# A change to a kernel

A Trainium2 kernel in Tile for eight cores. Each change is traced through the code before it is run; then its result is given, and at the end why.

## The inputs

From the reference program:

~~~python
D_MODEL = 2048
BATCH = 1
SEQ = 512
DEPTH = 1
CHUNK = 64
QBLOCK = 128
FOX_HEADS = 16
FOX_HEAD_DIM = 64
FOX_WIDTH = FOX_HEADS * FOX_HEAD_DIM
MLA_HEADS = 8
MLA_NOPE_DIM = 128
MLA_ROPE_DIM = 64
MLA_V_DIM = 128
MLA_Q_LORA = 512
MLA_KV_LORA = 256
MLA_QK_DIM = MLA_NOPE_DIM + MLA_ROPE_DIM
MLA_WIDTH = MLA_HEADS * MLA_V_DIM
ROPE_THETA = 10000.0
D_FF = 4 * D_MODEL
LN_EPS = 1e-5
RMS_EPS = 1e-6
N_ADA = 6
IN_SPLITS = (3 * FOX_WIDTH, FOX_HEADS, MLA_Q_LORA, MLA_KV_LORA, MLA_ROPE_DIM, D_MODEL, D_MODEL)
D_IN = sum(IN_SPLITS)
kernel_name = 'hybrid_fox_mla_sqrelu_block'
_drawn_inputs = setup_float32
def setup_float32(seed: int = 0) -> dict:
    key = jax.random.key(0)
    ks = jax.random.split(key, 24)
    beta = (8.0 * DEPTH) ** -0.25
    f32 = jnp.float32
    def nrm(k, shape, fan_in, mult=1.0):
        return jax.random.normal(k, shape, f32) * (fan_in ** -0.5) * mult
    def gain(k, shape):
        return 1.0 + 0.02 * jax.random.normal(k, shape, f32)
    def bias(k, shape):
        return 0.02 * jax.random.normal(k, shape, f32)
    return {
        'x': jax.random.normal(ks[0], (BATCH, SEQ, D_MODEL), f32),
        'c': jax.random.normal(ks[1], (BATCH, D_MODEL), f32),
        'w_ada': nrm(ks[2], (DEPTH, D_MODEL, N_ADA * D_MODEL), D_MODEL),
        'b_ada': bias(ks[3], (DEPTH, N_ADA * D_MODEL)),
        'w_in': nrm(ks[4], (DEPTH, D_MODEL, D_IN), D_MODEL),
        'b_forget': jax.random.uniform(ks[5], (DEPTH, FOX_HEADS), f32, minval=1.0, maxval=5.0),
        'g_q_norm': gain(ks[6], (DEPTH, MLA_Q_LORA)),
        'w_q_up': nrm(ks[7], (DEPTH, MLA_Q_LORA, MLA_HEADS * MLA_QK_DIM), MLA_Q_LORA),
        'g_kv_norm': gain(ks[8], (DEPTH, MLA_KV_LORA)),
        'w_kv_up': nrm(ks[9], (DEPTH, MLA_KV_LORA, MLA_HEADS * (MLA_NOPE_DIM + MLA_V_DIM)), MLA_KV_LORA),
        'w_branch_fox': nrm(ks[10], (DEPTH, FOX_WIDTH, D_MODEL), FOX_WIDTH),
        'w_branch_mla': nrm(ks[11], (DEPTH, MLA_WIDTH, D_MODEL), MLA_WIDTH),
        'w_out': nrm(ks[12], (DEPTH, D_MODEL, D_MODEL), D_MODEL, beta),
        'ln1_g': gain(ks[13], (DEPTH, D_MODEL)),
        'ln1_b': bias(ks[14], (DEPTH, D_MODEL)),
        'w_mlp_up': nrm(ks[15], (DEPTH, D_MODEL, D_FF), D_MODEL),
        'w_mlp_down': nrm(ks[16], (DEPTH, D_FF, D_MODEL), D_FF, beta),
        'ln2_g': gain(ks[17], (DEPTH, D_MODEL)),
        'ln2_b': bias(ks[18], (DEPTH, D_MODEL)),
    }
def setup_float32(seed=0):
    import zlib
    import numpy as np
    out = dict(_drawn_inputs(seed))
    spreads = {}
    factors = {'g_q_norm': 8.0,
     'w_q_up': 3.512,
     'g_kv_norm': 8.0,
     'ln1_g': 2.758,
     'ln1_b': 2.81,
     'ln2_g': 2.83,
     'ln2_b': 2.843}
    for name, (base, spread) in spreads.items():
        noise = np.random.default_rng([zlib.crc32(name.encode()), seed]).standard_normal(out[name].shape)
        drawn = base * np.exp(spread * noise) if base else spread * noise
        out[name] = __import__('jax').numpy.asarray(drawn.astype(out[name].dtype))
    for name, factor in factors.items():
        out[name] = (out[name] * factor).astype(out[name].dtype)
    return out
def setup_inputs():
    return {k: jnp.asarray(v).astype(jnp.bfloat16) for k, v in setup_float32(0).items()}
~~~

## The kernel

This version passes the check below.

~~~python
import math
import numpy as np
import ml_dtypes
from concourse import bass, mybir
F32 = mybir.dt.float32
BF = mybir.dt.bfloat16
ACT = mybir.ActivationFunctionType
ALU = mybir.AluOpType
AX = mybir.AxisListType
GROUPS = [list(range(8))]
ALL = ("core_a", "core_b", "hbm")
P = 128
D = 2048
S = 512
ALPHA = 2.0 ** 0.25
LN_EPS = 1e-5
RMS_EPS = 1e-6
CW = 106
MLA_SCALE = 192.0 ** -0.5
def input_shard_spec():
    return {
        "x": (None, None, ALL),
        "w_q_up": (None, None, ALL),
        "w_kv_up": (None, None, ALL),
        "w_branch_fox": (None, None, ALL),
        "w_branch_mla": (None, None, ALL),
        "w_out": (None, None, ALL),
        "w_mlp_up": (None, None, ALL),
        "w_mlp_down": (None, ALL, None),
        "ln1_g": (None, ALL),
        "ln1_b": (None, ALL),
        "ln2_g": (None, ALL),
        "ln2_b": (None, ALL),
    }
def _const_tables():
    bf = ml_dtypes.bfloat16
    ident = np.eye(P, dtype=np.float32)
    q = np.arange(P)[:, None]
    k = np.arange(P)[None, :]
    mask_f = np.where(k <= q, 0.0, -1e30)
    mask_m = np.where(k // 64 <= q // 64, 0.0, -1e30)
    g = CW * np.arange(8)[:, None] + np.arange(P)[None, :]
    valid = np.arange(P)[None, :] < CW
    isq = ((g >= 16) & (g < 528) & valid).astype(np.float32)
    iskv = ((g >= 528) & (g < 784) & valid).astype(np.float32)
    mats = [ident, mask_f, mask_m]
    selrot = np.zeros((P, P), np.float32)
    for i in range(64):
        p = 528 + 256 + i - 7 * CW
        selrot[p, i] = 1.0
        if i >= 32:
            selrot[p, 64 + i - 32] = -1.0
        else:
            selrot[p, 64 + i + 32] = 1.0
    fold = np.tile(np.eye(64, dtype=np.float32), (2, 2))
    mats += [selrot, fold]
    pos = np.arange(S, dtype=np.float32)
    inv = (10000.0 ** (-np.arange(0, 64, 2, dtype=np.float32) / 64)).astype(np.float32)
    ang = inv[:, None] * pos[None, :]
    cos = np.concatenate([np.cos(ang)] * 2, 0)
    sin = np.concatenate([np.sin(ang)] * 2, 0)
    return (
        np.ascontiguousarray(np.stack(mats, 1)).astype(bf),
        np.concatenate([cos, sin], 0).astype(bf),
        np.eye(16, dtype=np.float32),
        np.ascontiguousarray(np.stack([isq.T, iskv.T], 2)[:CW]).astype(bf),
        np.ones((8 * CW,), bf),
    )
def kernel(tc, ins, outs):
    nc = tc.nc
    mats_np, tabs_np, eye16_np, own_np, one_np = _const_tables()
    mats_d = nc.inline_tensor(mats_np, name="mats")
    tabs_d = nc.inline_tensor(tabs_np, name="tabs")
    eye_d = nc.inline_tensor(eye16_np, name="eye16")
    own_d = nc.inline_tensor(own_np, name="own")
    one_d = nc.inline_tensor(one_np, name="onevec")
    gcat = nc.dram_tensor("gcat", [8 * CW], BF)
    out = outs[0]
    with tc.sbuf_pool(name="main", bufs=1) as MP, tc.psum_pool(name="ps", bufs=1) as PS:
        def ring(shape, dtype, name):
            return MP.tile(shape, dtype, name=name, tag="w", bufs=20)
        def vring(shape, dtype, name):
            return MP.tile(shape, dtype, name=name, tag="v", bufs=7)
        def gbuf(name):
            return MP.tile([P, 8, 512], BF, name=name, tag="g8", bufs=4)
        def t(shape, dtype, name, bufs=1, tag=None):
            return MP.tile(shape, dtype, name=name, tag=tag or name, bufs=bufs)
        def f2(shape, dtype, name):
            return MP.tile(shape, dtype, name=name, tag="f2", bufs=8)
        def psA(shape, dtype=F32, name="psa"):
            return PS.tile(shape, dtype, name=name, tag="A", bufs=4)
        def psS(shape, dtype=F32, name="pss"):
            return PS.tile(shape, dtype, name=name, tag="S", bufs=2)
        def psT(shape, dtype=BF, name="pst"):
            return PS.tile(shape, dtype, name=name, tag="T", bufs=2)
        def exchange(dst, src, stream=None, **kw):
            with tc.collective(replica_groups=GROUPS, shared_outs=[dst], sems=1, stream=stream) as cc:
                (recv,) = cc.sems
                inc = cc.remote_dma_broadcast_einops(dst, src, remote_sem=recv, **kw)
                cc.wait_inc(recv, inc, acquire=[dst])
        mm = nc.tensor.matmul
        V = nc.vector
        A = nc.scalar
        GP = nc.gpsimd
        EN = mybir.EngineType
        A.preload_act_table_set("natural_log_exp_and_others")
        pid = nc.sync.partition_id()
        paced = []
        def wload(dst, src, eng=None):
            d = (eng or nc.sync).dma_start(out=dst, in_=src)
            depth = 4 if len(paced) < 5 else 3 if len(paced) < 12 else 2
            if len(paced) >= depth:
                tc.add_manual_dep(d.ins, paced[-depth].ins.name,
                                  mybir.DependencyInfo(mybir.DependencyClass.Sync, mybir.DependencyReason.DATA), reason="paced load")
            paced.append(d)
            return d
        def load_ada(v):
            tiles = []
            src = ins["w_ada"][0, :, bass.ds(pid * 256 + v * D, 256)].rearrange("(p k) c -> p k c", k=16)
            for h in range(2):
                a = ring([P, 8, 256], BF, f"ada{v}_{h}")
                wload(a[:], src[:, 8 * h:8 * h + 8, :])
                tiles.append(a)
            return tiles
        held = {}
        def hold(name, inst):
            tc.add_manual_dep(held[name].ins, inst.ins.name,
                              mybir.DependencyInfo(mybir.DependencyClass.Sync, mybir.DependencyReason.DATA), reason="exchanges first")
        def load_win(col, width, name):
            wt = ring([P, 16, width], BF, name)
            held[name] = wload(wt[:], ins["w_in"][0, :, bass.ds(col, width)].rearrange("(k p) c -> p k c", p=P))
            return wt
        ada = {}
        ms_region = tc.manual_schedule(engines={EN.SP, EN.PE, EN.DVE, EN.Activation})
        ms_region.__enter__()
        mats = t([P, 5, P], BF, "mats_sb")
        A.dma_start(out=mats[:, 0:1, :], in_=mats_d[:, 0:1, :])
        ident = mats[:, 0, :]
        xo = t([P, 4, 256], BF, "xo")
        A.dma_start(out=xo[:], in_=ins["x"][0].rearrange("(b p) d -> p b d", p=P))
        cT = t([P, 16], BF, "cT")
        A.dma_start(out=cT[:], in_=ins["c"][0, :].rearrange("(p k) -> p k", p=P))
        rows = t([8, 256], BF, "rows")
        GP.dma_start(out=gcat[0:16], in_=one_d[0:16])
        GP.dma_start(out=gcat[784:848], in_=one_d[784:848])
        GP.dma_start(out=gcat[16:528], in_=ins["g_q_norm"][0, :])
        GP.dma_start(out=gcat[528:784], in_=ins["g_kv_norm"][0, :])
        ada[1] = load_ada(1)
        nc.sync.dma_start(out=rows[0:6, :], in_=ins["b_ada"][0].rearrange("(v d) -> v d", v=6)[:, bass.ds(pid * 256, 256)])
        nc.sync.dma_start(out=rows[6:7, :], in_=ins["ln1_g"][:, :])
        nc.sync.dma_start(out=rows[7:8, :], in_=ins["ln1_b"][:, :])
        wc = load_win(pid * CW + 3072, CW, "wc")
        bfor = t([16, 1], BF, "bfor")
        nc.sync.dma_start(out=bfor[:], in_=ins["b_forget"][0, :].unsqueeze(1))
        own = t([CW, 1, 2], BF, "own")
        nc.sync.dma_start(out=own[:], in_=own_d[:, bass.ds(pid, 1), :])
        gown = t([CW, 1], BF, "gown")
        nc.sync.dma_start(out=gown[:], in_=gcat[bass.ds(pid * CW, CW)].unsqueeze(1))
        onehot = t([P, 2], F32, "onehot")
        nc.sync.dma_start(out=onehot[64:80, :], in_=eye_d[:, bass.ds(pid * 2, 2)])
        nc.sync.dma_start(out=onehot[96:112, :], in_=eye_d[:, bass.ds(pid * 2, 2)])
        whi = vring([P, 16, CW], BF, "whi")
        wlo = vring([P, 16, CW], BF, "wlo")
        wk = load_win(pid * P + 1024, P, "wk")
        ada[0] = load_ada(0)
        wq = load_win(pid * P, P, "wq")
        wv = load_win(pid * P + 2048, P, "wv")
        nc.sync.dma_start(out=mats[:, 1:5, :], in_=mats_d[:, 1:5, :])
        ones_bf = t([P, P], BF, "ones_bf")
        V.memset(ones_bf[:], 1.0)
        epsc = t([P, 4], F32, "epsc")
        V.memset(epsc[:, 0:2], 0.0)
        V.memset(epsc[:, 2:4], LN_EPS / ALPHA ** 2 * D / 8)
        ones_row = f2([P, S], F32, "ones_row")
        V.memset(ones_row[:], 1.0)
        qa = [t([112, S], BF, f"qa{h}") for h in range(2)]
        ka = [t([112, S], BF, f"ka{h}") for h in range(2)]
        for h in range(2):
            GP.memset(qa[h][64:96, :], 0.0)
            GP.memset(ka[h][64:96, :], 0.0)
        wqu = t([P, 5, 256], BF, "wqu")
        wkv = t([P, 4, 256], BF, "wkv")
        GP.memset(wqu[:, 0, :], 0.0)
        GP.memset(wkv[:, 0, :], 0.0)
        GP.memset(wkv[:, 3, :], 0.0)
        th = t([P, 16], F32, "th")
        A.activation(th[:], cT[:], ACT.Exp, scale=-1.0)
        sc = t([P, 16], F32, "sc")
        V.tensor_scalar(out=sc[:], in0=th[:], scalar1=1e30, scalar2=1.0, op0=ALU.min, op1=ALU.add)
        V.reciprocal(sc[:], sc[:])
        V.tensor_tensor(out=sc[:], in0=sc[:], in1=cT[:], op=ALU.mult)
        scb = t([P, 16, 2], BF, "scb")
        V.tensor_copy(scb[:, :, 0], sc[:])
        V.tensor_tensor(out=scb[:, :, 1], in0=sc[:], in1=scb[:, :, 0], op=ALU.subtract)
        xt = t([P, 2, S], BF, "xt")
        xps = []
        for j in range(2):
            xp = psT([P, S], BF, "xp")
            for b in range(4):
                nc.tensor.transpose(out=xp[:, b * P:(b + 1) * P], in_=xo[:, b, j * P:(j + 1) * P], identity=ident)
            xps.append(xp)
        def mod_mm(vs):
            ps = psS([P, len(vs), 2, 2], F32, "modp")
            for i, v in enumerate(vs):
                for j in range(2):
                    for k in range(16):
                        mm(ps[:, i, j, :], ada[v][k // 8][:, k % 8, j * P:(j + 1) * P], scb[:, k, :], start=k == 0, stop=k == 15)
            return ps
        def mod_sum(ps, vs, name):
            sums = t([P, len(vs), 2], F32, name)
            V.tensor_reduce(out=sums[:], in_=ps[:], axis=AX.X, op=ALU.add)
            return sums
        def mod_cols(vs, name):
            return mod_sum(mod_mm(vs), vs, name)
        warm = psA([P, S], name="warm")
        def keep_warm(n):
            for i in range(n):
                mm(warm[:], ident, xo[:, 0:2, :].rearrange("p b d -> p (b d)"), start=True, stop=True)
        keep_warm(4)
        def send_mod(v, name):
            mps = mod_cols((v,), f"mod{v}")
            ms = t([P, 2], F32, f"ms{v}")
            last = V.scalar_tensor_tensor(out=ms[:], in0=mps[:, 0, :], scalar=float(v), in1=vec[:, :, v], op0=ALU.add, op1=ALU.add)
            g = t([P, 8, 2], F32, f"mg{v}")
            exchange(g[:], ms[:], stream="st", repeat="R p f -> S p R f")
            return g, last
        vps = psS([P, 2, 8], BF, "vps")
        for j in range(2):
            nc.tensor.transpose(out=vps[:, j, :], in_=rows[:, j * P:(j + 1) * P], identity=mats[0:8, 0, 0:8])
        vec = t([P, 2, 8], F32, "vec")
        V.tensor_copy(vec[:], vps[:])
        mgs, last = send_mod(1, "scale")
        xT = [gbuf(f"xT{j}") for j in range(2)]
        for i, (j, ts) in enumerate([(0, slice(0, 256)), (0, slice(256, S)), (1, slice(0, S))]):
            last = V.tensor_copy(xt[:, j, ts], xps[j][:, ts])
            exchange(xT[j][:, :, ts], xt[:, j, ts], stream=("h0", "h1", "d0")[i], repeat="R p f -> S p R f")
        hold("wk", last)
        keep_warm(7)
        pcs = [psA([P, 256], name="pc") for _ in range(2)]
        DTS = [2 * r + j for j in range(2) for r in range(8)]
        def c_part(j, h):
            for q in range(2):
                for e, w in enumerate((whi, wlo)):
                    for r in range(4 * q, 4 * q + 4):
                        dt = 2 * r + j
                        mm(pcs[h][0:CW, :], w[:, dt, :], xT[j][:, r, 256 * h:256 * h + 256], start=e + dt == 0, stop=e == 1 and dt == 15)
        uT = [vring([P, 4, S], BF, f"uT{j}") for j in range(4)]
        def U(dt):
            return uT[2 * (dt % 2) + dt // 8][:, dt // 2 % 4, :]
        def make_u(j):
            for r in range(8):
                dt = 2 * r + j
                s1 = mgs[:, r, j:j + 1]
                s2 = mgh[:, r, j:j + 1]
                if r % 3 < 2 and r < 7:
                    V.tensor_scalar(out=U(dt), in0=xT[j][:, r, :], scalar1=s1, scalar2=s2, op0=ALU.mult, op1=ALU.add)
                else:
                    A.activation(U(dt), xT[j][:, r, :], ACT.Identity, bias=s2, scale=s1)
        wss = {}
        def scale_w(w, name, quads=((0, 0), (0, 1), (1, 0), (1, 1)), act=()):
            if name not in wss:
                wss[name] = ring([P, 16, P], BF, name)
            for j, q in quads:
                ds4 = slice(8 * q + j, 8 * q + 8, 2)
                if (j, q) in act:
                    for r in range(4 * q, 4 * q + 4):
                        A.activation(wss[name][:, 2 * r + j, :], w[:, 2 * r + j, :], ACT.Copy, scale=mgs[:, r, j:j + 1])
                else:
                    V.tensor_tensor(out=wss[name][:, ds4, :], in0=w[:, ds4, :],
                                    in1=mgs[:, 4 * q:4 * q + 4, j:j + 1].broadcast_to([P, 4, P]), op=ALU.mult)
        def kq_part(p, name, a=0, b=16):
            for i in range(a, b):
                dt = DTS[i]
                mm(p[:], wss[name][:, dt, :], xT[dt % 2][:, dt // 2, :], start=i == 0, stop=i == 15)
        def shift_bias(w, n, name):
            bp = psS([P, 2], F32, name + "p")
            for dt in range(16):
                mm(bp[0:n, :], w[:, dt, :], shl[:, dt // 2, dt % 2, :], start=dt == 0, stop=dt == 15)
            b = t([n, 1], F32, name)
            V.tensor_reduce(out=b[:], in_=bp[0:n, :], axis=AX.X, op=ALU.add)
            return b
        def w_hi(j, r):
            A.activation(whi[:, 2 * r + j, :], wc[:, 2 * r + j, :], ACT.Copy, scale=mgs[:, r, j:j + 1])
        def w_lo(j, r):
            dt = 2 * r + j
            V.scalar_tensor_tensor(out=wlo[:, dt, :], in0=wc[:, dt, :], scalar=mgs[:, r, j:j + 1], in1=whi[:, dt, :],
                                   op0=ALU.mult, op1=ALU.subtract)
        V.tensor_tensor(out=whi[:, 0:8:2, :], in0=wc[:, 0:8:2, :], in1=mgs[:, 0:4, 0:1].broadcast_to([P, 4, CW]), op=ALU.mult)
        for j in range(2):
            for r in range(8):
                if j or r > 3:
                    w_hi(j, r)
                w_lo(j, r)
        gof = t([CW, 1], F32, "gof")
        V.tensor_copy(gof[:], gown[:])
        for j in range(2):
            for h in range(2):
                c_part(j, h)
        scale_w(wk, "wks")
        pk = psA([P, S], name="pk")
        kq_part(pk, "wks", 0, 8)
        mgh, last = send_mod(0, "shift")
        kq_part(pk, "wks", 8, 16)
        shl = t([P, 8, 2, 2], BF, "shl")
        V.tensor_copy(shl[:, :, :, 0], mgh[:])
        V.tensor_tensor(out=shl[:, :, :, 1], in0=mgh[:], in1=shl[:, :, :, 0], op=ALU.subtract)
        scale_w(wq, "wqs", ((0, 0), (0, 1)), ((0, 1),))
        cb = shift_bias(wc, CW, "cb")
        cv = f2([CW, S], F32, "cv")
        chi = t([CW, S], BF, "cs")
        csq = f2([CW, S], BF, "csq")
        for h in range(2):
            hs = slice(256 * h, 256 * h + 256)
            V.tensor_scalar(out=cv[:, hs], in0=pcs[h][0:CW, :], scalar1=cb[:], scalar2=gof[:], op0=ALU.add, op1=ALU.mult)
            chi_op = A.copy(chi[:, hs], cv[:, hs])
        for h in range(2):
            hs = slice(256 * h, 256 * h + 256)
            A.activation(csq[:, hs], pcs[h][0:CW, :], ACT.Square, bias=cb[:])
        cgh = gbuf("cgh")
        cgl = gbuf("cgl")
        exchange(cgh[0:CW], chi[:], stream="h0", repeat="R p f -> S p R f")
        scale_w(wq, "wqs", ((1, 0), (1, 1)))
        kb = shift_bias(wk, P, "kb")
        pq = psA([P, S], name="pq")
        kq_part(pq, "wqs")
        rsp = psS([P, 4, 2], F32, "rsp")
        for b in range(4):
            mm(rsp[:, b, :], csq[:, b * P:(b + 1) * P], own[:, 0, :], start=True, stop=True)
        scale_w(wv, "wvs")
        rss = t([P, 8], F32, "rss")
        V.tensor_copy(rss[:], rsp[:].rearrange("p a b -> p (a b)"))
        rsg = t([P, 8, 8], F32, "rsg")
        exchange(rsg[:], rss[:], stream="st", repeat="R p f -> S p R f")
        qb = shift_bias(wq, P, "qb")
        V.tensor_scalar(out=qb[:], in0=qb[:], scalar1=0.125, scalar2=None, op0=ALU.mult)
        pv = psA([P, 4, P], name="pv")
        for b in range(4):
            for i, dt in enumerate(DTS):
                mm(pv[:, b, :], xT[dt % 2][:, dt // 2, b * P:(b + 1) * P], wss["wvs"][:, dt, :], start=i == 0, stop=i == 15)
        make_u(0)
        FG = slice(64, 80)
        nbf = t([16, 1], F32, "nbf")
        V.tensor_scalar(out=nbf[:], in0=bfor[:], scalar1=-1.0, scalar2=None, op0=ALU.mult)
        fy = f2([P, S], F32, "fy")
        V.tensor_scalar(out=fy[FG], in0=cgh[0:16, 0, :], scalar1=-1.0, scalar2=nbf[:], op0=ALU.mult, op1=ALU.add)
        fa = f2([P, S], F32, "fa")
        A.activation(fa[FG], fy[FG], ACT.Abs)
        A.activation(fa[FG], fa[FG], ACT.Exp, scale=-1.0)
        A.activation(fa[FG], fa[FG], ACT.Ln, bias=1.0)
        for h in range(2):
            V.tensor_scalar(out=ka[h][0:64, :], in0=pk[64 * h:64 * h + 64, :], scalar1=kb[64 * h:64 * h + 64, :], scalar2=None, op0=ALU.add)
        for h in range(2):
            A.activation(qa[h][0:64, :], pq[64 * h:64 * h + 64, :], ACT.Identity, bias=qb[64 * h:64 * h + 64, :], scale=0.125)
        make_u(1)
        V.scalar_tensor_tensor(out=fa[FG], in0=fy[FG], scalar=0.0, in1=fa[FG], op0=ALU.max, op1=ALU.add)
        fc = f2([P, S], F32, "fc")
        V.tensor_tensor_scan(out=fc[FG], data0=ones_row[FG], data1=fa[FG], initial=0.0, op0=ALU.mult, op1=ALU.add)
        V.tensor_copy(ka[0][FG, :], fc[FG])
        V.tensor_tensor(out=ka[0][96:112, :], in0=fc[FG], in1=ka[0][FG, :], op=ALU.subtract)
        V.tensor_copy(ka[1][FG, :], ka[0][FG, :])
        V.tensor_copy(ka[1][96:112, :], ka[0][96:112, :])
        clo = t([CW, S], BF, "rkv")
        V.tensor_tensor(out=clo[:], in0=cv[:], in1=chi[:], op=ALU.subtract)
        exchange(cgl[0:CW], clo[:], stream="h1", repeat="R p f -> S p R f")
        vb = shift_bias(wv, P, "vb")
        vf = t([P, 4, P], BF, "vf")
        V.tensor_copy(vf[:], pv[:])
        for h in range(2):
            for base in (64, 96):
                GP.tensor_copy(qa[h][base:base + 16, :], onehot[base:base + 16, h:h + 1].broadcast_to([16, S]))
        wg = []
        for s in range(2):
            src = ins["w_in"][0, :, bass.ds(pid * 256 + 3920 + s * D, 256)].rearrange("(k p) c -> p k c", p=P)
            for h in range(2):
                w = ring([P, 8, 256], BF, f"wg{s}_{h}")
                held[f"wg{s}_{h}"] = wload(w[:], src[:, 8 * h:8 * h + 8, :])
                wg.append(w)
            if s == 0:
                hold("wg0_0", chi_op)
                nc.sync.dma_start(out=wqu[16:CW, 0, 0:192], in_=ins["w_q_up"][0, 0:90, :])
                nc.sync.dma_start(out=wqu[0:CW, 1:4, 0:192], in_=ins["w_q_up"][0, 90:408, :].rearrange("(r p) c -> p r c", p=CW))
                nc.sync.dma_start(out=wqu[0:104, 4, 0:192], in_=ins["w_q_up"][0, 408:512, :])
                nc.sync.dma_start(out=wkv[104:CW, 0, :], in_=ins["w_kv_up"][0, 0:2, :])
                nc.sync.dma_start(out=wkv[0:CW, 1:3, :], in_=ins["w_kv_up"][0, 2:214, :].rearrange("(r p) c -> p r c", p=CW))
                nc.sync.dma_start(out=wkv[0:42, 3, :], in_=ins["w_kv_up"][0, 214:256, :])
                tabs = t([P, S], BF, "tabs_sb")
                nc.sync.dma_start(out=tabs[:], in_=tabs_d[:])
        bc4 = t([P, 4, 256], BF, "bc4")
        for i, nme in enumerate(("ln1_g", "ln1_b", "ln2_g", "ln2_b")):
            nc.sync.dma_start(out=bc4[:, i, :], in_=ins[nme][0, :].partition_broadcast(P))
        wbr = []
        for nme in ("w_branch_fox", "w_branch_mla"):
            w = ring([P, 8, 256], BF, nme)
            wload(w[:], ins[nme][0].rearrange("(k p) c -> p k c", p=P))
            wbr.append(w)
        wo = []
        for h in range(2):
            w = ring([P, 8, 256], BF, f"wo{h}")
            wload(w[:], ins["w_out"][0, h * 1024:(h + 1) * 1024, :].rearrange("(k p) c -> p k c", p=P))
            wo.append(w)
        for v in (2, 4, 3, 5):
            ada[v] = load_ada(v)
        w1 = []
        for h in range(8):
            w = ring([P, 2, 1024], BF, f"w1_{h}")
            held[f"w1_{h}"] = wload(w[:], ins["w_mlp_up"][0, h * 256:(h + 1) * 256, :].rearrange("(k p) c -> p k c", p=P))
            w1.append(w)
        w2 = []
        for h in range(8):
            w = ring([P, D], BF, f"w2_{h}")
            held[f"w2_{h}"] = wload(w[:], ins["w_mlp_down"][0, h * P:(h + 1) * P, :])
            w2.append(w)
        tg = [vring([P, 4, 256], F32, f"tg{h}") for h in range(2)]
        gps = {}
        def gates_mm(half, s, j, a=0, b=16):
            hs = slice(half * 256, half * 256 + 256)
            if j == 0 and a == 0:
                gps[half, s] = psA([P, 2, 256], name="gp")
            gp = gps[half, s]
            for dt in range(a, b):
                mm(gp[:, j, :], wg[2 * s + dt // 8][:, dt % 8, j * P:(j + 1) * P], U(dt)[:, hs],
                   start=dt == 0, stop=dt == 15)
        def gates_act(half, s):
            ge = f2([P, 2, 256], F32, "ge")
            A.activation(ge[:], gps[half, s][:], ACT.Exp, scale=-1.0)
            V.tensor_scalar(out=ge[:], in0=ge[:], scalar1=1e18, scalar2=None, op0=ALU.min)
            A.activation(ge[:], ge[:], ACT.Ln, bias=1.0)
            A.activation(tg[half][:, 2 * s:2 * s + 2, :], ge[:], ACT.Exp, scale=-1.0)
        def gates(half, s):
            gates_mm(half, s, 0)
            gates_mm(half, s, 1)
            gates_act(half, s)
        rtot = t([P, 4, 2], F32, "rtot")
        V.tensor_reduce(out=rtot[:].rearrange("p a b -> p (a b)"), in_=rsg[:].rearrange("p r f -> p f r"), axis=AX.X, op=ALU.add)
        V.tensor_scalar(out=rtot[:, :, 0], in0=rtot[:, :, 0], scalar1=1.0 / (512 * MLA_SCALE ** 2),
                        scalar2=RMS_EPS / MLA_SCALE ** 2, op0=ALU.mult, op1=ALU.add)
        V.tensor_scalar(out=rtot[:, :, 1], in0=rtot[:, :, 1], scalar1=1.0 / 256, scalar2=RMS_EPS, op0=ALU.mult, op1=ALU.add)
        rroot = t([P, 4, 2], F32, "rroot")
        A.activation(rroot[:], rtot[:], ACT.Ln)
        A.activation(rroot[:], rroot[:], ACT.Exp, scale=-0.5)
        rhl = [t([P, 4, 2], BF, f"rhl{e}") for e in range(2)]
        V.tensor_copy(rhl[0][:], rroot[:])
        V.tensor_tensor(out=rhl[1][:], in0=rroot[:], in1=rhl[0][:], op=ALU.subtract)
        for n, r0, r1 in ((CW, 0, 4), (104, 4, 5)):
            A.activation(wqu[0:n, r0:r1, 192:224], wqu[0:n, r0:r1, 160:192], ACT.Copy, scale=-1.0)
            A.copy(wqu[0:n, r0:r1, 224:256], wqu[0:n, r0:r1, 128:160])
        gates_mm(0, 0, 0)
        gates_mm(0, 0, 1)
        rbc = {}
        for i in (1, 0):
            rp = psA([P, S], name="rp")
            for b in range(4):
                for e in range(2):
                    mm(rp[:, b * P:(b + 1) * P], rhl[e][:, b, i:i + 1].broadcast_to([P, P]), ident, start=e == 0, stop=e == 1)
            rb = f2([P, S], F32, "rb")
            A.copy(rb[:], rp[:])
            rbc[i] = rb
        tabq = f2([P, S], F32, "tabq")
        def hilo(ps, scale_bc, name):
            full = f2([P, S], F32, name + "f")
            V.tensor_tensor(out=full[:], in0=ps[:], in1=scale_bc[:], op=ALU.mult)
            hi = t([P, S], BF, name)
            A.copy(hi[:], full[:])
            lo = t([P, S], BF, name + "l")
            V.tensor_tensor(out=lo[:], in0=full[:], in1=hi[:], op=ALU.subtract)
            return hi, lo
        mla = {}
        def fill_k():
            pkn = psA([P, S], name="pkn")
            for i, src in enumerate((cgh, cgl)):
                for r in range(4):
                    mm(pkn[:], wkv[0:CW, r, 0:P], src[0:CW, 4 + r, :], start=i + r == 0, stop=i * r == 3)
            V.tensor_tensor(out=tabq[:], in0=rbc[0][:], in1=tabs[:], op=ALU.mult)
            mla["k"] = hilo(pkn, rbc[1], "kn")
            gates_act(0, 0)
        def fill_q():
            pqn = psA([P, S], name="pqn")
            for i, src in enumerate((cgh, cgl)):
                for r in range(5):
                    n = 104 if r == 4 else CW
                    mm(pqn[:], wqu[0:n, r, 0:P], src[0:n, r, :], start=i + r == 0, stop=i * r == 4)
            mla["q"] = hilo(pqn, rbc[0], "qn")
        ybuf = [t([P, 2, 256], BF, f"y{h}") for h in range(2)]
        kr = t([P, S], BF, "kr")
        qr = t([P, S], BF, "qr")
        vm = t([P, 4, P], BF, "vm")
        def fill_kr():
            pra = psA([P, S], name="pra")
            mm(pra[:], mats[0:CW, 3, :], cgh[0:CW, 7, :], start=True, stop=True)
            krp = f2([P, S], BF, "krp")
            V.tensor_tensor(out=krp[:], in0=pra[:], in1=tabs[:], op=ALU.mult)
            return krp
        def fold_kr(krp):
            prb = psA([P, S], name="prb")
            mm(prb[:], mats[:, 4, :], krp[:], start=True, stop=True)
            A.copy(kr[:], prb[:])
        def fill_qr():
            pqr = psA([P, S], name="pqr")
            for r in range(5):
                n = 104 if r == 4 else CW
                mm(pqr[:], wqu[0:n, r, P:256], cgh[0:n, r, :], start=r == 0, stop=r == 4)
            V.tensor_tensor(out=qr[:], in0=pqr[:], in1=tabq[:], op=ALU.mult)
        def fill_vm():
            pvm = psA([P, 4, P], name="pvm")
            for b in range(4):
                for r in range(4):
                    mm(pvm[:, b, :], cgh[0:CW, 4 + r, b * P:(b + 1) * P], wkv[0:CW, r, P:256], start=r == 0, stop=r == 3)
            for b in range(4):
                A.activation(vm[:, b, :], pvm[:, b, :], ACT.Copy, scale=rroot[:, b, 1:2])
        g1h, s2p, gpr, bpr = [t([P, 2], F32, n) for n in ("g1h", "s2p", "gpr", "bpr")]
        def fill_gate1():
            mp2 = mod_cols((2,), "mod1")
            V.tensor_tensor(out=g1h[:], in0=mp2[:, 0, :], in1=vec[:, :, 2], op=ALU.add)
            V.tensor_scalar(out=g1h[:], in0=g1h[:], scalar1=1.0 / ALPHA, scalar2=None, op0=ALU.mult)
        mod2 = {}
        def mod2_mm(v):
            mod2[v] = mod_cols((v,), f"mod{v}")
        def mod2_g():
            V.scalar_tensor_tensor(out=s2p[:], in0=mod2[4][:, 0, :], scalar=1.0, in1=vec[:, :, 4], op0=ALU.add, op1=ALU.add)
            V.tensor_tensor(out=gpr[:], in0=vec[:, :, 6], in1=s2p[:], op=ALU.mult)
        def mod2_b():
            V.tensor_tensor(out=bpr[:], in0=mod2[3][:, 0, :], in1=vec[:, :, 3], op=ALU.add)
            V.tensor_tensor(out=s2p[:], in0=vec[:, :, 7], in1=s2p[:], op=ALU.mult)
            V.tensor_tensor(out=bpr[:], in0=bpr[:], in1=s2p[:], op=ALU.add)
        def att_s(kind, qi):
            w = (qi + 1) * P
            qs = slice(qi * P, qi * P + P)
            sp = psS([P, S], F32, "sp")
            if kind < 2:
                mm(sp[:, 0:w], qa[kind][:, qs], ka[kind][:, 0:w], start=True, stop=False)
                mm(sp[:, w - P:w], ident, mats[:, 1, :], start=False, stop=True)
            else:
                (kn, knl), (qn, qnl) = mla["k"], mla["q"]
                mm(sp[:, 0:w], qn[:, qs], kn[:, 0:w], start=True, stop=False)
                mm(sp[:, 0:w], qn[:, qs], knl[:, 0:w], start=False, stop=False)
                mm(sp[:, 0:w], qnl[:, qs], kn[:, 0:w], start=False, stop=False)
                mm(sp[:, 0:w], qr[:, qs], kr[:, 0:w], start=False, stop=False)
                mm(sp[:, w - P:w], ident, mats[:, 2, :], start=False, stop=True)
            nm = t([P, 1], F32, "nm", bufs=4)
            V.tensor_reduce(out=nm[:], in_=sp[:, 0:w], axis=AX.X, op=ALU.max, negate=True)
            pe = t([P, S], BF, "pe", bufs=4)
            sm = t([P, 1], F32, "sm", bufs=4)
            A.activation(pe[:, 0:w], sp[:, 0:w], ACT.Exp, bias=nm[:], accum_out=sm[:])
            return pe, sm
        def att_n(kind, qi, pe, sm):
            w = (qi + 1) * P
            rs = t([P, 1], F32, "rs", bufs=4)
            V.reciprocal(rs[:], sm[:])
            V.tensor_scalar(out=pe[:, 0:w], in0=pe[:, 0:w], scalar1=rs[:], scalar2=None, op0=ALU.mult)
        def att_t(kind, qi, pe, sm):
            pt = psT([P, 4, P], BF, "pt")
            for kb in range(qi + 1):
                nc.tensor.transpose(out=pt[:, kb, :], in_=pe[:, kb * P:(kb + 1) * P], identity=ident)
            pT = t([P, 4, P], BF, "pT", bufs=4)
            if kind == 2:
                A.copy(pT[:, 0:qi + 1, :], pt[:, 0:qi + 1, :])
            else:
                V.tensor_copy(pT[:, 0:qi + 1, :], pt[:, 0:qi + 1, :])
            return pT
        def att_v(kind, qi, half, pT):
            yp = psA([P, P], name="yp")
            vv = vf if kind < 2 else vm
            for kb in range(qi + 1):
                mm(yp[:], vv[:, kb, :], pT[:, kb, :], start=kb == 0, stop=kb == qi)
            o = slice((qi % 2) * P, (qi % 2) * P + P)
            if kind < 2:
                r = slice(64 * kind, 64 * kind + 64)
                V.tensor_scalar(out=ybuf[half][r, 0, o], in0=yp[r, :], scalar1=vb[r, :], scalar2=None, op0=ALU.add)
            else:
                A.copy(ybuf[half][:, 1, o], yp[:])
        mgb = []
        mts = {}
        bps = {}
        yg = []
        def branch_mm(half, s, j):
            if j == 0:
                bps[half, s] = psA([P, 2, 256], name="bp")
            for r in range(8):
                mm(bps[half, s][:, j, :], wbr[s][:, r, j * P:(j + 1) * P], yg[half][:, r, s * 256:s * 256 + 256], start=r == 0, stop=r == 7)
        def branch(half, s, done=False):
            if not done:
                branch_mm(half, s, 0)
                branch_mm(half, s, 1)
            bp = bps[half, s]
            mt = t([P, 2, 256], BF, f"mt{s}", tag="pT", bufs=4)
            V.tensor_tensor(out=mt[:], in0=bp[:], in1=tg[half][:, 2 * s:2 * s + 2, :], op=ALU.mult)
            mts[half, s] = mt
            if s == 1:
                ml = t([P, 2, 256], BF, "ml", tag=f"y{half}")
                last = V.tensor_tensor(out=ml[:], in0=mts[half, 0][:], in1=mt[:], op=ALU.add)
                hold(("w1_5", "w1_7")[half], last)
                g = gbuf(f"mgb{half}")
                mgb.append(g)
                exchange(g[:].rearrange("p r (t f) -> p r t f", t=2), ml[:], stream=f"h{half}", repeat="R p t f -> S p R t f")
        def send_y(half):
            g = gbuf(f"yg{half}")
            yg.append(g)
            exchange(g[:].rearrange("p r (t f) -> p r t f", t=2), ybuf[half][:], stream=f"h{half}",
                     repeat="R p t f -> S p R t f")
        units = [(k, 2 * h + q, h) for h in range(2) for ks in ((0, 1), (2,)) for q in range(2) for k in ks]
        fill = {1: [fill_k], 2: [fill_q, lambda: mla.update(kr=fill_kr())],
                3: [fill_qr, fill_vm, lambda: fold_kr(mla["kr"]), lambda: gates_mm(0, 1, 0)],
                4: [lambda: gates_mm(0, 1, 1, 0, 8)],
                5: [lambda: (gates_mm(0, 1, 1, 8, 16), gates_act(0, 1))],
                6: [lambda: gates_mm(1, 0, 0, 0, 8)], 7: [lambda: gates_mm(1, 0, 0, 8, 16)], 8: [fill_gate1],
                9: [lambda: gates_mm(1, 0, 1, 0, 8)], 10: [lambda: (gates_mm(1, 0, 1, 8, 16), gates_act(1, 0))],
                12: [lambda: branch_mm(0, 0, 0)], 13: [lambda: branch_mm(0, 0, 1)], 14: [lambda: gates_mm(1, 1, 0, 0, 8)]}
        stS, stT = {}, {}
        n = len(units)
        for i in range(n + 3):
            if i < n:
                stS[i] = att_s(*units[i][:2])
            if 1 <= i <= n:
                att_n(*units[i - 1][:2], *stS[i - 1])
            for f in fill.get(i, []):
                f()
            if 2 <= i <= n + 1:
                stT[i - 2] = att_t(*units[i - 2][:2], *stS[i - 2])
            if i >= 3:
                att_v(*units[i - 3], stT[i - 3])
                if i - 3 == n // 2 - 1:
                    send_y(0)
                if i - 3 == n - 1:
                    send_y(1)
        zz = []
        ug = []
        rstd1 = []
        zqs = []
        sg1 = []
        schls = []
        ops = {}
        def wout(half, j, a=0, b=16):
            if j == 0 and a == 0:
                zz.append(t([P, 2, 256], BF, f"z{half}", tag=f"ka{half}"))
                zqs.append(t([P, 2, 256], BF, "zq", tag=("knl", "qnl")[half]))
            if a == 0:
                ops[half, j] = psA([P, 256], name="op")
            op = ops[half, j]
            for k in range(a, b):
                mm(op[:], wo[k // 8][:, k % 8, j * P:(j + 1) * P], mgb[half][:, k // 2, (k % 2) * 256:(k % 2) * 256 + 256],
                   start=k == 0, stop=k == 15)
        def wout_out(half, j):
            z, zq, op = zz[half], zqs[half], ops[half, j]
            V.scalar_tensor_tensor(out=z[:, j, :], in0=op[:], scalar=g1h[:, j:j + 1], in1=xt[:, j, half * 256:half * 256 + 256],
                                   op0=ALU.mult, op1=ALU.add)
            V.tensor_tensor(out=zq[:, j, :], in0=z[:, j, :], in1=z[:, j, :], op=ALU.mult)
        def ln1_stats(half):
            z, zq = zz[half], zqs[half]
            sp = psS([P, 4], F32, "stp")
            for i, src in enumerate((z, zq)):
                for b in range(2):
                    for j in range(2):
                        mm(sp[:, 2 * i + b:2 * i + b + 1], src[:, j, b * P:(b + 1) * P], ones_bf[:, 0:1], start=j == 0, stop=j == 1)
            st = t([P, 4], F32, "st", bufs=2)
            V.tensor_tensor(out=st[:], in0=sp[:], in1=epsc[:], op=ALU.add)
            sg = t([P, 8, 4], F32, "sg", bufs=2)
            exchange(sg[:], st[:], stream="st", repeat="R p f -> S p R f")
            sg1.append(sg)
        def ln1_scale(half):
            sg = sg1[half]
            tot = t([P, 4], F32, "tot", bufs=2)
            V.tensor_reduce(out=tot[:], in_=sg[:].rearrange("p r f -> p f r"), axis=AX.X, op=ALU.add)
            m2 = t([P, 2], F32, "m2", bufs=2)
            V.tensor_tensor(out=m2[:], in0=tot[:, 0:2], in1=tot[:, 0:2], op=ALU.mult)
            V.scalar_tensor_tensor(out=m2[:], in0=m2[:], scalar=-1.0 / D, in1=tot[:, 2:4], op0=ALU.mult, op1=ALU.add)
            sc4 = t([P, 4], F32, f"sc4{half}")
            A.activation(m2[:], m2[:], ACT.Ln, scale=1.0 / D)
            A.activation(sc4[:, 0:2], m2[:], ACT.Exp, scale=-0.5)
            V.scalar_tensor_tensor(out=sc4[:, 2:4], in0=tot[:, 0:2], scalar=-1.0 / D, in1=sc4[:, 0:2], op0=ALU.mult, op1=ALU.mult)
            rstd1.append(sc4)
            dgs = [f2([P, 4, P], BF, "dg") for _ in range(2)]
            for i in range(2):
                A.activation(dgs[0][:, i, :], ident, ACT.Copy, scale=sc4[:, i:i + 1])
            shi = t([P, 4], BF, "shi", bufs=2)
            V.tensor_copy(shi[:], sc4[:])
            slo = t([P, 4], F32, f"slo{half}")
            V.tensor_tensor(out=slo[:], in0=sc4[:], in1=shi[:], op=ALU.subtract)
            for i in range(2, 4):
                V.tensor_scalar(out=dgs[0][:, i, :], in0=ident, scalar1=sc4[:, i:i + 1], scalar2=None, op0=ALU.mult)
            for i in range(4):
                if i < 3:
                    V.tensor_scalar(out=dgs[1][:, i, :], in0=ident, scalar1=slo[:, i:i + 1], scalar2=None, op0=ALU.mult)
                else:
                    A.activation(dgs[1][:, i, :], ident, ACT.Copy, scale=slo[:, i:i + 1])
            schls.append(dgs)
        zgs = {}
        def ln1_zg(half):
            zgs[half] = f2([P, 2, 256], F32, "zg")
            for j in range(2):
                V.tensor_scalar(out=zgs[half][:, j, :], in0=zz[half][:, j, :], scalar1=gpr[:, j:j + 1], scalar2=None, op0=ALU.mult)
        def ln1_bc(half):
            z, schl = zz[half], schls[half]
            bps2 = [psS([P, 2, P], F32, "bcp"), psA([P, 2, P], name="bcn")]
            for i, bp in enumerate(bps2):
                for e, dg in enumerate(schl):
                    mm(bp[:].rearrange("p a b -> p (a b)"), ones_bf[:], dg[:, 2 * i:2 * i + 2, :].rearrange("p a b -> p (a b)"),
                       start=e == 0, stop=e == 1)
            t1 = f2([P, 2, 256], F32, "t1")
            w1s = f2([P, 2, 256], F32, "w1s")
            rb, nb = [bp[:].rearrange("p a b -> p (a b)") for bp in bps2]
            u2 = t([P, 2, 256], BF, "u2", tag=f"qa{half}")
            g = gbuf(f"ug{half}")
            ug.append(g)
            for j in range(2):
                A.activation(w1s[:, j, :], nb, ACT.Identity, bias=bpr[:, j:j + 1], scale=gpr[:, j:j + 1])
                V.tensor_tensor(out=t1[:, j, :], in0=zgs[half][:, j, :], in1=rb, op=ALU.mult)
                last = V.tensor_tensor(out=u2[:, j, :], in0=t1[:, j, :], in1=w1s[:, j, :], op=ALU.add)
                exchange(g[:, :, j * 256:j * 256 + 256], u2[:, j, :], stream=f"{'hd'[j]}{half}", repeat="R p f -> S p R f")
            if half == 0:
                hold("w2_0", last)
        hT = [vring([P, 8, 256], BF, f"hT{h}") for h in range(2)]
        def up(half, hts):
            for pair in [hts[i:i + 2] for i in range(0, len(hts), 2)]:
                hps = [psA([P, 256], name="hp") for _ in pair]
                for j in range(2):
                    for hp, ht in zip(hps, pair):
                        for r in range(8):
                            k = 2 * r + j
                            mm(hp[:], w1[r][:, j, ht * P:(ht + 1) * P], ug[half][:, r, j * 256:j * 256 + 256], start=k == 0, stop=k == 15)
                for hp, ht in zip(hps, pair):
                    rl = t([P, 256], BF, "rl", bufs=3)
                    A.activation(rl[:], hp[:], ACT.Relu)
                    V.tensor_tensor(out=hT[half][:, ht, :], in0=rl[:], in1=rl[:], op=ALU.mult)
        g2 = t([P, 256], F32, "g2")
        gneg = t([P, 256], F32, "gneg")
        V.tensor_scalar(out=gneg[:], in0=bc4[:, 2, :], scalar1=-1.0 / D, scalar2=None, op0=ALU.mult)
        def gate2():
            gc = t([P, 2], F32, "gc")
            V.tensor_tensor(out=gc[:], in0=mod_cols((5,), "mod5")[:, 0, :], in1=vec[:, :, 5], op=ALU.add)
            gh = t([P, 2], BF, "gh")
            V.tensor_copy(gh[:], gc[:])
            gl = t([P, 2], F32, "gl")
            V.tensor_tensor(out=gl[:], in0=gc[:], in1=gh[:], op=ALU.subtract)
            dgs = []
            for src in (gc, gl):
                dg = f2([P, 2, P], BF, "g2d")
                for j in range(2):
                    A.activation(dg[:, j, :], ident, ACT.Copy, scale=src[:, j:j + 1])
                dgs.append(dg)
            return dgs
        def gate2_bc(dgs):
            g2p = psS([P, 256], F32, "g2p")
            for e, dg in enumerate(dgs):
                mm(g2p[:], ones_bf[:], dg[:].rearrange("p a b -> p (a b)"), start=e == 0, stop=e == 1)
            A.copy(g2[:], g2p[:])
        x1 = []
        def residual(half):
            for b in (2 * half, 2 * half + 1):
                x = t([P, 256], F32, "x1", tag="pe", bufs=4)
                zt = psT([P, 2, P], BF, "zt")
                for j in range(2):
                    nc.tensor.transpose(out=zt[:, j, :], in_=zz[half][:, j, (b % 2) * P:(b % 2) * P + P], identity=ident)
                s4 = rstd1[half]
                V.tensor_scalar(out=x[:], in0=zt[:].rearrange("p a b -> p (a b)"), scalar1=s4[:, b % 2:b % 2 + 1],
                                scalar2=s4[:, 2 + b % 2:3 + b % 2], op0=ALU.mult, op1=ALU.add)
                V.scalar_tensor_tensor(out=x[:], in0=x[:], scalar=ALPHA, in1=bc4[:, 0, :], op0=ALU.mult, op1=ALU.mult)
                V.scalar_tensor_tensor(out=x[:], in0=bc4[:, 1, :], scalar=ALPHA, in1=x[:], op0=ALU.mult, op1=ALU.add)
                x1.append(x)
        parts, rvs, rr, sts, sgs, outs_d, sqs, obs, rss2, rgs = {}, {}, {}, {}, {}, {}, {}, {}, {}, {}
        WHOLE = [(0, 256, 2)]
        SPLIT = [(0, 192, 2), (192, 64, 8)]
        def down_mm(b, pieces, i, ch):
            c0, w, per = pieces[i]
            half = b // 2
            ts = slice((b % 2) * P, (b % 2) * P + P)
            key = (b, i)
            if ch == 0:
                parts[key] = (vring if w >= 192 else f2)([P, 8, w], BF, f"part{b}_{i}")
            last = ch == 8 // per - 1
            dst = parts[key][:, per * ch:per * ch + per, :]
            n = per // 2 if last else per
            for h in range(per // n):
                dp = psA([P, n, w], name="dp")
                for ht in range(8):
                    r0 = per * ch + n * h
                    rhs = w2[ht][:].rearrange("p (r c) -> p r c", r=8)[:, r0:r0 + n, c0:c0 + w]
                    mm(dp[:], hT[half][:, ht, ts], rhs, start=ht == 0, stop=ht == 7)
                if i == 1 and h == 1:
                    V.tensor_copy(dst[:, n:per], dp[:])
                else:
                    A.copy(dst[:, n * h:n * h + n], dp[:])
            if last:
                rvs[key] = (ring if w >= 192 else f2)([P, 8, w], BF, f"rv{b}_{i}")
                exchange(rvs[key][:], parts[key][:], stream=f"d{(b + i) % 2}", rearrange="R p S f -> S p R f")
        def ln2_sum(b, pieces, i):
            c0, w, _ = pieces[i]
            cs = slice(c0, c0 + w)
            np_ = len(pieces)
            if i == 0:
                sts[b] = t([P, 2, np_ + 1], F32, f"st2_{np_}", bufs=2 if np_ == 1 else 1)
                V.memset(sts[b][:, 0, np_:], 0.0)
                V.memset(sts[b][:, 1, np_:], LN_EPS * D ** 2 / 8)
                rr[b] = t([P, 256], F32, "r", tag=("cs", "rkv")[b % 2])
            rv, st, r = rvs[b, i], sts[b], rr[b]
            if b == 3:
                ap = psS([P, w], F32, "ap")
                for k in range(8):
                    mm(ap[:], ident, rv[:, k, :], start=k == 0, stop=k == 7)
            else:
                for h in (4, 2):
                    V.tensor_tensor(out=rv[:, 0:h, :], in0=rv[:, 0:h, :], in1=rv[:, h:2 * h, :], op=ALU.add)
                ap = t([P, w], F32, "ap", tag="pT", bufs=4)
                V.tensor_tensor(out=ap[:], in0=rv[:, 0, :], in1=rv[:, 1, :], op=ALU.add)
            a3 = t([P, 256], F32, "a3", tag=("vf", "vm")[b % 2])
            V.tensor_tensor(out=a3[:, cs], in0=ap[:], in1=g2[:, cs], op=ALU.mult)
            V.scalar_tensor_tensor(out=r[:, cs], in0=a3[:, cs], scalar=1.0, in1=x1[b][:, cs], op0=ALU.mult, op1=ALU.add,
                                   accum_out=st[:, 0, i:i + 1])
        def ln2_sq(b, pieces, i):
            c0, w, _ = pieces[i]
            cs = slice(c0, c0 + w)
            r, st = rr[b], sts[b]
            rq2 = t([P, 256], F32, "rq2", tag="pT", bufs=4)
            sqs[b] = A.activation(rq2[:, cs], r[:, cs], ACT.Square, scale=D ** 0.5, accum_out=st[:, 1, i:i + 1])
        def ln2_send(b, pieces):
            n = len(pieces) + 1
            sg = t([P, 8, 2, n], F32, f"sg2_{n}")
            exchange(sg[:], sts[b][:], stream="st" if b < 3 else "sl", repeat="R p f i -> S p R f i")
            sgs[b] = sg
            rg = f2([P, 256], F32, "rg")
            V.tensor_tensor(out=rg[:], in0=rr[b][:], in1=bc4[:, 2, :], op=ALU.mult)
            rgs[b] = rg
        def ln2_out(b):
            sg = sgs[b]
            tot = t([P, 2], F32, "tot2", bufs=2)
            V.tensor_reduce(out=tot[:], in_=sg[:].rearrange("p r f i -> p f r i"), axis=AX.XY, op=ALU.add)
            m2 = t([P, 1], F32, "m22", bufs=2)
            V.scalar_tensor_tensor(out=m2[:], in0=tot[:, 0:1], scalar=tot[:, 0:1], in1=tot[:, 1:2], op0=ALU.mult, op1=ALU.subtract)
            V.scalar_tensor_tensor(out=rgs[b][:], in0=gneg[:], scalar=tot[:, 0:1], in1=rgs[b][:], op0=ALU.mult, op1=ALU.add)
            rs = t([P, 1], F32, "rs2", bufs=2)
            A.activation(m2[:], m2[:], ACT.Ln, scale=-1.0 / D ** 2)
            A.activation(rs[:], m2[:], ACT.Exp, scale=-0.5)
            rss2[b] = rs
        def ln2_last(b):
            ob = t([P, 256], BF, "ob", bufs=2)
            V.scalar_tensor_tensor(out=ob[:], in0=rgs[b][:], scalar=rss2[b][:], in1=bc4[:, 3, :], op0=ALU.mult, op1=ALU.add)
            obs[b] = ob
        def ln2_gather(b):
            ob = obs[b]
            og = ring([P, 8, 256], BF, f"og{b}")
            for i, tk in enumerate([slice(0, P)] if b < 3 else [slice(0, 64), slice(64, P)]):
                exchange(og[tk], ob[tk], stream=f"h{b % 2}" if b < 3 else f"o{i}", repeat="R p f -> S p R f")
                outs_d[b] = nc.sync.dma_start(out=out[0, b * P + tk.start:b * P + tk.stop, :], in_=og[tk].rearrange("p r f -> p (r f)"))
        branch(0, 0, True)
        branch(0, 1)
        gates_mm(1, 1, 0, 8, 16)
        gates_mm(1, 1, 1)
        gates_act(1, 1)
        branch(1, 0)
        branch(1, 1)
        wout(0, 0)
        wout_out(0, 0)
        wout(0, 1)
        wout_out(0, 1)
        mod2_mm(4)
        ln1_stats(0)
        mod2_g()
        ln1_zg(0)
        ln1_scale(0)
        wout(1, 0)
        mod2_mm(3)
        mod2_b()
        ln1_bc(0)
        wout(1, 1)
        wout_out(1, 0)
        wout_out(1, 1)
        g2d = gate2()
        up(0, (0, 1))
        ln1_stats(1)
        gate2_bc(g2d)
        ln1_zg(1)
        ln1_scale(1)
        up(0, (2, 3))
        up(0, (4,))
        ln1_bc(1)
        up(0, (5,))
        up(0, (6, 7))
        residual(0)
        up(1, (0, 1, 2, 3))
        residual(1)
        up(1, (4, 5, 6, 7))
        for b in range(4):
            order = [(WHOLE, 0, ch) for ch in range(4)] if b < 3 else [(SPLIT, 0, ch) for ch in range(4)] + [(SPLIT, 1, 0)]
            for n, (pieces, i, ch) in enumerate(order):
                if b and n == len(order) - 1:
                    ln2_out(b - 1)
                    ln2_last(b - 1)
                    ln2_gather(b - 1)
                down_mm(b, pieces, i, ch)
                if b and n == 0:
                    ln2_sum(b - 1, WHOLE, 0)
                if b and n == len(order) - 3:
                    ln2_sq(b - 1, WHOLE, 0)
                    ln2_send(b - 1, WHOLE)
        for i in range(2):
            ln2_sum(3, SPLIT, i)
            ln2_sq(3, SPLIT, i)
        ln2_send(3, SPLIT)
        ln2_out(3)
        ln2_last(3)
        ln2_gather(3)
        tc.add_manual_dep(outs_d[2].ins, sqs[3].ins.name,
                          mybir.DependencyInfo(mybir.DependencyClass.Sync, mybir.DependencyReason.DATA), reason="moments first")
        ms_region.__exit__(None, None, None)
~~~

## The check

Each version is built for the chip and then run in the instruction-level simulator with its race detector on. The run must end, and the outputs must be finite and agree with the reference within bounds. A version can fail by a data race, a semaphore race, a deadlock, NaN or inf, wrong values, a read of memory that it has not written, or a refusal by the build. The simulator fills memory that was never written with NaN and refuses most reads of bytes that still belong to an earlier tile. Tile gives a tile its slot at its first write; tiles of one tag take their slots in the order in which the code first writes them, while other ready work may be reordered; a deadlock over slots is found when the kernel is built.

## Change 1, to the kernel above

~~~diff
--- before.py
+++ after.py
@@ -78,7 +78,7 @@
     out = outs[0]
     with tc.sbuf_pool(name="main", bufs=1) as MP, tc.psum_pool(name="ps", bufs=1) as PS:
         def ring(shape, dtype, name):
-            return MP.tile(shape, dtype, name=name, tag="w", bufs=20)
+            return MP.tile(shape, dtype, name=name, tag="w", bufs=18)
         def vring(shape, dtype, name):
             return MP.tile(shape, dtype, name=name, tag="v", bufs=7)
         def gbuf(name):
@@ -161,6 +161,7 @@
         nc.sync.dma_start(out=onehot[96:112, :], in_=eye_d[:, bass.ds(pid * 2, 2)])
         whi = vring([P, 16, CW], BF, "whi")
         wlo = vring([P, 16, CW], BF, "wlo")
+        wss = {n: t([P, 16, P], BF, n, tag="ws", bufs=3) for n in ("wks", "wqs", "wvs")}
         wk = load_win(pid * P + 1024, P, "wk")
         ada[0] = load_ada(0)
         wq = load_win(pid * P, P, "wq")
@@ -256,10 +257,7 @@
                     V.tensor_scalar(out=U(dt), in0=xT[j][:, r, :], scalar1=s1, scalar2=s2, op0=ALU.mult, op1=ALU.add)
                 else:
                     A.activation(U(dt), xT[j][:, r, :], ACT.Identity, bias=s2, scale=s1)
-        wss = {}
         def scale_w(w, name, quads=((0, 0), (0, 1), (1, 0), (1, 1)), act=()):
-            if name not in wss:
-                wss[name] = ring([P, 16, P], BF, name)
             for j, q in quads:
                 ds4 = slice(8 * q + j, 8 * q + 8, 2)
                 if (j, q) in act:
@@ -300,6 +298,7 @@
         pk = psA([P, S], name="pk")
         kq_part(pk, "wks", 0, 8)
         mgh, last = send_mod(0, "shift")
+        hold("wv", last)
         kq_part(pk, "wks", 8, 16)
         shl = t([P, 8, 2, 2], BF, "shl")
         V.tensor_copy(shl[:, :, :, 0], mgh[:])
~~~

### Trace

1. Hunks in order.
 - Hunk 1: `ring` (tag "w") goes from `bufs=20` to `bufs=18`.
 - Hunk 2: `wss` becomes a dict of three [P,16,128] BF tiles, tag "ws", `bufs=3`.
 - Hunk 3: the old `wss = {}` and the lazy `ring` allocation in `scale_w` go.
 - Hunk 4: `hold("wv", last)` follows `send_mod(0, "shift")`, so the `wv` load waits for the `ms0` write on VectorE.

2. Space. A "w" slot is 4096 B (`w1` is 2*1024*2). Is there room?
 - Pools: w 18*4096 = 73728; v 7*4096 = 28672; g8 4*8192 = 32768; f2 8*2048 = 16384; ws 3*4096 = 12288. Sum 163840.
 - Large singles: mats 1280, xo 2048, rows 512, ones_bf 256, qa/ka 4096, wqu 2560, wkv 2048, xt 2048, cs/rkv 2048, vf/vm 2048, bc4 2048, tabs 1024, kn/knl/qn/qnl 4096, y 2048, kr/qr 2048, pe 4096, pT 4096, rl 1536, g2/gneg 2048, ob 1024. Sum 43008.
 - Small tiles rounded to 32 B come to about 3328.
 - Total is about 210176 B. The Trainium skill's SBUF page gives about 208 KiB usable, 212992 B. Some 2.8 KB remain. One more ring slot (19) would not fit; 18 does.

3. "ws" tiles. Three tiles, three slots, so no reuse. `wks` is written in all four (j, q) quads before `kq_part(pk, "wks", 0, 8)`. `wqs` gets (0,0),(0,1) in one call and (1,0),(1,1) in the next, both before `kq_part(pq, "wqs")`. `wvs` is filled by `scale_w(wv, "wvs")` before the `pv` loop. The dict stands before `scale_w` and `kq_part` run, and its keys are exactly the names used.

4. Ring order with 18 slots, by first write: 1-2 ada1, 3 wc, 4 wk, 5-6 ada0, 7 wq, 8 wv, 9-12 wg, 13-14 wbr, 15-16 wo, 17-18 ada2, 19-20 ada4, 21-22 ada3, 23-24 ada5, 25-32 w1, 33-40 w2, then rv0, og0, rv1, og1, rv2, og2, rv3_0, og3 (41-48). Can a load wait on a release that needs a later load?
 - First reuses: 19 takes ada1_0, freed after `send_mod(1, ...)`; 21 and 22 take ada0, freed after `send_mod(0, "shift")`; 23 takes wc and 24 takes wk, freed by `shift_bias`; 25 and 26 take wq and wv, freed by their `shift_bias` and scaling.
 - Middle: 27 and 28 (w1_2, w1_3) take ada2, read at fill 8; 29 (w1_4) takes wg0_0, last read at fill 10; 31 and 32 (w1_6, w1_7) take wg1_0 and wg1_1, last read by `gates_mm(1, 1, 1)`. All of these stand before `up(0, (0, 1))` on TensorE, and none reads w1.
 - 33 and 34 (w2_0, w2_1) take the wbr tiles, freed by `branch(1, 0)` and `branch(1, 1)`, also before any `up`. The rest of w2 takes ada4, ada3 and wo, used by then; w2 is first read in `down_mm`.
 - Last: 41-42 take ada5, read in `gate2`; 43-48 take w1_0 to w1_5, free after `up(1, (4, 5, 6, 7))`, which precedes every `down_mm`.
 No release depends on a load behind it in the SP queue.

5. The new hold. SP runs in program order, so everything after the `wv` load waits for `ms0`. Does `ms0` need anything behind it? It needs `vec` (rows), ada0, and on VectorE before it whi/wlo (wc, mgs), `gof` (gown) and `wks` (wk). TensorE before it runs `c_part` and half of `pk`. Every load named is issued ahead of `wv`, and the readers of `wv` come after `ms0`.

6. Does the `mats[:, 1:5, :]` load, now stuck behind `wv`, block the `ident` transposes? If a whole tile were one dependency, the old `hold("wk", last)` would already be a cycle: that copy needs the `xp` transposes, traced after this load. So mats[:,0] is tracked apart. Slices 1:5 are first read at `att_s`.

7. Could exchanges queue on SP behind `wv`, while `ms0` needs the mgs and xT exchanges? Compare `w1_5`, held on the `ml` of half 0, which needs the `send_y(0)` exchange traced after that load. A shared SP order would hang there in the version that passes. The exchanges are therefore not behind SP loads. The issuing code itself is not printed.

8. `held["wv"]` is set by `load_win`. The new edge leads from the VectorE write to a load that nothing earlier needs. Pacing looks only at earlier loads, and wg0_0 waits for `chi_op`, which follows `ms0` without needing wg.

9. Weighing. No fault was found. The riskiest points are the hold on `wv`, closed by ada0 and wk being issued ahead of it, and the SBUF total, which fits with about 2.8 KB spare. The forecast is a pass.

Verdict before the run: it passes the check (chance of passing: 87 in 100).

### Result

The version passed the check.

## Why change 1 passed

A near version deadlocked:

~~~text
concourse.bass_interp.DeadlockException: Deadlock detected!
Core 0, ins I-145, InstDMACopy from kernel.py::110 deadlocked waiting for instruction I-418, InstTensorScalarPtr from kernel.py::223 to complete in instruction I-145
Core 0, ins I-146, InstDMACopy from kernel.py::168 deadlocked waiting for instruction I-145, InstDMACopy from kernel.py::110 to start in instruction I-146
Core 0, ins I-369, InstTensorTensor from kernel.py::269 deadlocked waiting for instruction I-145, InstDMACopy from kernel.py::110 to start in instruction I-369
[cut]
~~~

From that version to this one:

~~~diff
--- before.py
+++ after.py
@@ -79,5 +79,5 @@
     with tc.sbuf_pool(name="main", bufs=1) as MP, tc.psum_pool(name="ps", bufs=1) as PS:
         def ring(shape, dtype, name):
-            return MP.tile(shape, dtype, name=name, tag="w", bufs=20)
+            return MP.tile(shape, dtype, name=name, tag="w", bufs=18)
         def vring(shape, dtype, name):
             return MP.tile(shape, dtype, name=name, tag="v", bufs=7)
@@ -162,4 +162,5 @@
         whi = vring([P, 16, CW], BF, "whi")
         wlo = vring([P, 16, CW], BF, "wlo")
+        wss = {n: t([P, 16, P], BF, n, tag="ws", bufs=3) for n in ("wks", "wqs", "wvs")}
         wk = load_win(pid * P + 1024, P, "wk")
         ada[0] = load_ada(0)
@@ -257,8 +258,5 @@
                 else:
                     A.activation(U(dt), xT[j][:, r, :], ACT.Identity, bias=s2, scale=s1)
-        wss = {}
         def scale_w(w, name, quads=((0, 0), (0, 1), (1, 0), (1, 1)), act=()):
-            if name not in wss:
-                wss[name] = ring([P, 16, P], BF, name)
             for j, q in quads:
                 ds4 = slice(8 * q + j, 8 * q + 8, 2)
~~~

The delicate place is `hold("wv", last)`: the `wv` load waits for the `ms0` write on VectorE, and every SP load behind it waits too. That is safe only if nothing up to `ms0` needs `wv` to have started.

VectorE runs `scale_w(wk, "wks")` before `ms0`. Here `wks` sits in tag "ws", three tiles in three slots, so its write needs only `wk` and `mgs`. `ada0` and `wk` are issued ahead of `wv`, so `ms0` completes and the load is released.

The near version has the hold too, but `wss[name] = ring([P, 16, P], BF, name)` put `wks` in tag "w". The stated rule decides: tiles of one tag are first written in code order, so `wks` cannot be written before `wv`. The message shows it: I-145 waits for I-418 to complete, and I-369 for I-145 to start. Likely I-145 is the `wv` load, I-418 the `ms0` write and I-369 the first `wks` multiply. `tc.manual_schedule` keeps VectorE's instructions in the order written, which puts I-369 ahead of I-418 and closes the cycle. I-146, likely the `mats[:, 1:5, :]` load, merely queues behind.

The original kernel shared the tag but had no hold on `wv`. Cutting the ring to 18 offsets most of the new 12288 bytes.

On a chip. No chip run of this version is shown, and a pass in the simulator leaves that open.

The trace in hindsight. Steps 3 and 5 decided it: `wks` needs no slot from "w", and `ms0` needs nothing behind `wv`. Neither says that the separate tag is what cuts an ordering edge from `wv` to `wks`, so the central risk was closed without being named.

Two statements of step 4 are false. "takes wg0_0, last read at fill 10": `gates_mm(1, 0, 1, 0, 8)` is its last reader, at fill 9; fill 10 reads `wg0_1`. "rv2, og2, rv3_0, og3": `rv3_0` comes before `og2`, because `ln2_gather(2)` runs just before the last `down_mm`. Neither alters the slot argument.

Step 7 rested on the code that issues an exchange's transfers, which is not printed. The pass settles that doubt for the simulator and shows that the space fits.

To carry over. When a load is made to wait for an instruction, check whether anything ahead of that instruction first writes a later tile of the load's own tag: slot order then adds an edge that no operand shows.
